# A change to a kernel

A Trainium2 kernel in raw Bass. Each change is traced through the code before it is run; then its result is given, and at the end why.

## The inputs

From the reference program:

~~~python
D_MODEL = 1024
BATCH = 1
SEQ = 512
DEPTH = 2
HEAD_DIM = 64
ATTN_HEADS = 8
ATTN_KV_HEADS = 2
ATTN_GROUP = ATTN_HEADS // ATTN_KV_HEADS
WINDOW = 128
ATTN_BLOCK = 128
ROPE_THETA = 10000.0
RET_HEADS = 4
RET_DK = 64
RET_DV = 64
RET_CHUNK = 128
GLA_HEADS = 4
GLA_DK = 32
GLA_DV = 64
GLA_CHUNK = 64
GLA_GATE_RANK = 16
GLA_GATE_NORMALIZER = 16.0
EPS = 1e-6
ATTN_W = ATTN_HEADS * HEAD_DIM
RET_W = RET_HEADS * RET_DV
GLA_W = GLA_HEADS * GLA_DV
D_MIX = ATTN_W + RET_W + GLA_W
IN_SIZES = (
    ATTN_HEADS * HEAD_DIM, ATTN_KV_HEADS * HEAD_DIM, ATTN_KV_HEADS * HEAD_DIM, ATTN_W,
    RET_HEADS * RET_DK, RET_HEADS * RET_DK, RET_HEADS * RET_DV, RET_W,
    GLA_HEADS * GLA_DK, GLA_HEADS * GLA_DK, GLA_HEADS * GLA_DV, GLA_W,
    GLA_GATE_RANK,
)
D_IN = sum(IN_SIZES)
IN_SPLITS = [int(s) for s in np.cumsum(IN_SIZES)[:-1]]
GRID_W = 64
CTX_LEN = 256
Q_BLOCK = 128
NEG_INF = -1e30
A_Q_HEADS = 8
A_KV_HEADS = 2
A_GROUP = A_Q_HEADS // A_KV_HEADS
B_HEADS = 8
def setup_inputs(seed=0):
    out = dict(first_inputs(seed))
    for name, value in second_inputs(seed + 1).items():
        if name != "x":
            out[name + "_2"] = value
    return out
def setup_inputs(seed=0):
    import zlib
    import numpy as np
    out = dict(_drawn_inputs(seed))
    spreads = {}
    factors = {'b_mod': 2.86,
     'pre_norm_gain': 3.553,
     'post_norm_gain': 6.371,
     'attn_sinks': 8.0,
     'gla_gate_b': 8.0,
     'gla_norm_gain': 8.0,
     'ev_sink_2': 8.0,
     'ev_q_norm_2': 6.237,
     'od_qk_norm_2': 8.0,
     'od_lambda_2': 8.0,
     'od_subln_2': 2.746}
    for name, (base, spread) in spreads.items():
        noise = np.random.default_rng([zlib.crc32(name.encode()), seed]).standard_normal(out[name].shape)
        drawn = base * np.exp(spread * noise) if base else spread * noise
        out[name] = __import__('jax').numpy.asarray(drawn.astype(out[name].dtype))
    for name, factor in factors.items():
        out[name] = (out[name] * factor).astype(out[name].dtype)
    return out
~~~

## The kernel

This version passes the check below. Parts that the changes do not touch are left out, as marked.

~~~python
from contextlib import ExitStack
import math
import numpy as np
import concourse.bass as bass
from concourse import mybir
F32 = mybir.dt.float32
F32R = mybir.dt.float32r
BF16 = mybir.dt.bfloat16
I32 = mybir.dt.int32
U32 = mybir.dt.uint32
ALU = mybir.AluOpType
ACT = mybir.ActivationFunctionType
AX = mybir.AxisListType.X
P = 128
D = 1024
KT = D // P
S = 512
CTX = 256
XT = S // P
CT = CTX // P
TOK = S + CTX
DEPTH = 2
EPS = 1e-6
NEG = -1e30
HALF = 512
# ... lines 26 to 36 left out
    at, cols = 0, {}
# ... lines 38 to 41 left out
STATIC_COLS, STATIC_W = _layout([("ident", P), ("ones", P)])
# ... lines 43 to 57 left out
    src, dst = np.arange(P)[:, None], np.arange(P)[None, :]
# ... lines 59 to 65 left out
    part = np.arange(P)[:, None] // 64
# ... lines 67 to 84 left out
        half = width // 4
# ... lines 86 to 91 left out
        for name, parts in (("cos", cos), ("sin", sin)):
# ... lines 93 to 96 left out
    def __init__(self, sem):
        self.sem, self.planned = sem, 0
    def plan(self, n):
        before = self.planned
        self.planned += n
        return before
class Steps:
    def __init__(self, eng, sem):
        self.eng, self.sem, self.n = eng, sem, 0
    def mark(self, ins):
        self.n += 1
        ins.then_inc(self.sem, 1)
        return self.n
    def chain(self, ins):
        self.eng.wait_ge(self.sem, self.mark(ins))
def build(nc, a, out):
    with ExitStack() as ctx:
        base = (nc.sbuf_base + 31) // 32 * 32
        room = nc.sbuf_usable_end - base
        place = [0]
        def at(name, shape, dt, offset):
            assert offset + int(np.prod(shape[1:])) * mybir.dt.size(dt) <= room, (name, offset)
            return nc.alloc_sbuf_tensor_at(name, shape, dt, offset=base + offset)
        def static(name, shape, dt=F32):
            t = at(name, shape, dt, place[0])
            place[0] += (int(np.prod(shape[1:])) * mybir.dt.size(dt) + 31) // 32 * 32
            return t
        def region(start):
            where = [start]
            def take(name, shape, dt=F32):
                t = at(name, shape, dt, where[0])
                where[0] += (int(np.prod(shape[1:])) * mybir.dt.size(dt) + 31) // 32 * 32
                return t
            take.where = where
            return take
        def signal(name):
            return Signal(ctx.enter_context(nc.semaphore(name)))
        ps = ctx.enter_context(nc.psum_tensor("ps", [P, 8, HALF], F32))
        X = static("x_tokens", [P, XT + CT, D])
        ht_at = place[0]
        HT = static("h_transposed", [P, 2, KT, TOK], F32R)
# ... lines 138 to 141 left out
        aux_at = place[0]
# ... lines 143 to 145 left out
        gate_rows = static("gate_rows", [P, 4, D])
        mod_cols = static("mod_columns", [P, 8, KT, 2])
        c_raw = static("c_raw", [P, 3, KT])
# ... lines 149 to 155 stand in the diff
        identb = static("ident_bf16", [P, P], BF16)
        window = static("window_bf16", [P, 2 * P], BF16)
        small_at, SMALL = place[0], 5696
        arena = small_at + SMALL
        ident = con[:, slice(*STATIC_COLS["ident"])]
        ones = con[:, slice(*STATIC_COLS["ones"])]
# ... lines 162 to 174 stand in the diff
        w_hi_ready, w_lo_ready, w_used = signal("w_hi_ready"), signal("w_lo_ready"), signal("w_used")
        phase_done = signal("phase_done")
        out_landed = signal("out_landed")
        dve_step, act_step, pool_step = signal("dve_step"), signal("act_step"), signal("pool_step")
        units_done = {"act": 0, "pool": 0, "pe": 0}
        phases_done = {"pe": 0, "act": 0, "dve": 0, "pool": 0}
        def phase_end(eng, name):
            phases_done[name] += 1
# ... lines 183 to 189 stand in the diff
        stream = []
        ring = {"weight": [], "mod": []}
        def ring_slot(sp, kind):
            u = len(stream)
            if u >= 4:
                before, n = stream[u - 4]
                sp.wait_ge((w_lo_ready if before == "weight" else mod_unit).sem, n + 1)
# ... lines 197 to 203 left out
        def weights_high(act, k, n):
            i = units_done["act"]
            units_done["act"] += 1
            u = ring["weight"][i]
            act.wait_ge(w_landed[u % 4].sem, 16 * (u // 4 + 1))
            if i >= 2:
                act.wait_ge(w_used.sem, i - 1)
            act.activation(w_hi[:, i % 2, 0:k * n], w_raw[:, u % 4, 0:k * n], ACT.Copy).then_inc(w_hi_ready.sem, 1)
        def weights_low(pool, k, n):
            i = units_done["pool"]
            units_done["pool"] += 1
            u = ring["weight"][i]
            pool.wait_ge(w_hi_ready.sem, i + 1)
            pool.tensor_tensor(w_lo[:, i % 2, 0:k * n], w_raw[:, u % 4, 0:k * n],
                               w_hi[:, i % 2, 0:k * n].bitcast(F32), ALU.subtract).then_inc(w_lo_ready.sem, 1)
# ... lines 219 to 228 left out
        mod_unit, mod_summed, mod_turned, mod_kept = (signal(n) for n in ("mod_unit", "mod_summed", "mod_turned", "mod_kept"))
        mod_ready = signal("mod_bias_cleared")
        turns_before = []
        class ModJob:
# ... lines 233 to 288 left out
            def turn(self, pe):
                pe.wait_ge(mod_summed.sem, self.k + 1)
                for r in range(self.turns):
                    m = self.turn0 + r
                    if m >= 2:
                        pe.wait_ge(mod_kept.sem, m - 1)
# ... lines 295 to 302 left out
            def keep(self, act):
# ... lines 304 to 315 stand in the diff
                    for n, kind, gain, targets in vectors for half in range(2)]
        class Modulation:
            def __init__(self, jobs, other_loads):
                self.jobs, self.other_loads = jobs, other_loads
# ... lines 320 to 333 left out
            def scalar(self, act):
                for job in self.jobs:
# ... lines 336 to 421 stand in the diff
                    weights_high(act, 2, HALF)
# ... lines 423 to 431 left out
        class MixTransposed:
# ... lines 433 to 463 left out
            def vector(self, dve):
                for g, (kt, tiles) in enumerate(self.groups):
# ... lines 466 to 471 left out
                    ins.then_inc(ht_low.sem, 1)
# ... lines 473 to 476 left out
        acc_ready, acc_free = signal("acc_ready"), signal("acc_free")
        class Linear:
            def __init__(self, w, chunks, dst, mods=()):
                self.w, self.chunks, self.dst = w, chunks, dst
                self.mods = list(mods) + [[]] * (len(chunks) - len(mods))
                self.a0 = acc_ready.plan(sum(len(t) - 1 for _, _, t in chunks))
                self.f0 = acc_free.plan(sum(len(t) for _, _, t in chunks))
# ... lines 484 to 494 stand in the diff
                            jobs[0].load(sp, q)
# ... lines 496 to 498 left out
            def scalar(self, act):
                before = []
                for c, ((c0, n, tiles), jobs) in enumerate(zip(self.chunks, self.mods)):
                    steps = self.beside["act"].get(c, [])
                    for q in range(4):
                        if c or q >= 2:
# ... lines 505 to 510 stand in the diff
                    before = jobs
                for job in before:
                    job.keep(act)
# ... lines 514 to 523 stand in the diff
                    for q in range(4):
# ... lines 525 to 528 left out
            def tensor(self, pe):
                first = 0
                for (c0, n, tiles), jobs in zip(self.chunks, self.mods):
                    for q in range(4):
                        w = weights_use(pe, 2, n)
# ... lines 534 to 539 stand in the diff
                                kt = 2 * q + j
                                if first == 0 and i == 0:
                                    wait_features(pe, self.source, kt)
                                ins = matmul3(pe, ps[:, i % 6, 0:n], [HT[:, s, kt, t * P:(t + 1) * P] for s in range(2)],
                                              [w[s][:, j, :] for s in range(2)], start=(kt == 0), stop=(kt == KT - 1))
                            if q == 3 and t != tiles[-1]:
                                ins.then_inc(acc_ready.sem, 1)
                        ins.then_inc(w_used.sem, 1)
# ... lines 548 to 550 left out
                    first += len(tiles)
# ... lines 552 to 597 stand in the diff
                pass
# ... lines 599 to 602 left out
        class Attention:
            TURN_BANK, SUM_BANK = 7, 6
# ... lines 605 to 649 left out
            def wait(self, eng, s, count):
                if count > 0:
                    eng.wait_ge(s.sem, self.b[s] + count)
# ... lines 653 to 814 left out
                    ins = dve.tensor_scalar(x["dst"], sums, self.st[:, 5, r:r + 1], None, ALU.mult)
                elif x["kind"] == "gated":
                    self.wait(dve, s_norm, 2 * s + 2)
                    ins = dve.tensor_tensor(x["dst"], sums, x["other"], ALU.mult)
                else:
                    ins = dve.tensor_copy(x["dst"], sums)
# ... lines 821 to 873 left out
            def square(self, act, s):
                o = self.order[s]
                self.wait(act, s_out, s + 1)
                self.wait(act, s_squared, o)
                act.activation(self.squares[3], self.steps[s]["dst"], ACT.Square, accum_out=self.squares[0][:, o:o + 1]).then_inc(s_squared.sem, 1)
# ... lines 879 to 895 left out
        def turn(srcs):
            return [("turn", s.shape[1], i * P, s) for i, s in enumerate(srcs)]
        class Pieces:
            def __init__(self, groups, pool=None):
                self.groups, self.pool = groups, pool
                self.t0 = made.plan(len(groups))
                self.kept = []
                free = 0
                for g in groups:
                    if "mask" in g or free % 2:
                        s = kept_v
                    else:
                        s = kept_a
                    free += "mask" not in g
                    self.kept.append((s, s.plan(1) + 1))
# ... lines 911 to 942 left out
                            ins = eng.tensor_scalar(dst, src, group["scale"], None, ALU.mult)
# ... lines 944 to 956 left out
            def __init__(self, act=None, dve=None, pool=None, sp=None):
                none = lambda eng: None
                self.scalar, self.vector, self.gpsimd, self.sync = act or none, dve or none, pool or none, sp or none
# ... lines 960 to 962 left out
        f_out, f_added = signal("ffn_out_ready"), signal("ffn_out_added")
# ... lines 964 to 970 stand in the diff
                self.w_in, self.w_out, self.T = w_in, w_out, tiles
# ... lines 972 to 980 left out
                for p, part in enumerate(self.parts):
# ... lines 982 to 984 left out
                    for h in range(2):
                        u += len(part)
                        self.out_unit[p, h] = self.w0 + u
# ... lines 988 to 993 stand in the diff
                for p, part in enumerate(self.parts):
# ... lines 995 to 1017 left out
            def scalar(self, act):
                n, before = self.T * P, None
                w, k = self.segs[0][1], len(self.segs)
                for p, part in enumerate(self.parts):
                    for g in part:
# ... lines 1023 to 1029 left out
                        act.wait_ge(w_used.sem, self.gate_unit[g])
# ... lines 1031 to 1035 left out
                    for i in range(2 * len(part)):
                        weights_high(act, 2, HALF)
                        if i == 1:
                            self.split_hidden(act, before, True)
                            before = None
# ... lines 1041 to 1049 stand in the diff
                    for g in part:
                        if g:
# ... lines 1052 to 1057 left out
                        before = g
                    for i in range(2 * len(part)):
                        weights_low(pool, 2, HALF)
                        if i == 1:
# ... lines 1062 to 1068 stand in the diff
                    for g in part:
                        for _ in range(3 if len(part) == 3 else 4):
                            if units:
                                job, q = units.pop(0)
                                job.sum(dve, q)
                        self.wait(dve, f_silu, g + 1)
                        dve.wait_ge(w_used.sem, self.up_unit[g])
                        self.wait(dve, f_low, 2 * g)
                        for a in range(2):
                            view = lambda z: z[:, a, 0:n].rearrange("p (s w) -> p s w", w=w)
# ... lines 1079 to 1086 stand in the diff
                            else:
                                dve.wait_ge(w_used.sem, self.out_unit[p, h])
                            if p == 0:
                                ins = dve.tensor_copy(y, ps[:, t, :])
                            else:
# ... lines 1092 to 1097 stand in the diff
                    for g in part:
                        for what, free in ((0, f_silu), (4, f_full)):
                            for half in range(2):
                                w = weights_use(pe, 4, GROUP)
                                if half == 0:
                                    self.wait(pe, free, g if free is f_silu else 2 * g)
                                    if what and p and g == part[0] and self.mods[p - 1]:
                                        job = self.mods[p - 1][-1]
                                        pe.wait_ge(mod_kept.sem, job.turn0 + job.turns)
                                for a in range(2):
                                    for s, (c0, n) in enumerate(self.segs):
                                        bank = what + a * k + s
                                        if half == 0 and p and g == part[0] and bank < self.T:
                                            self.wait(pe, f_added, i - self.T + bank + 1)
# ... lines 1112 to 1147 left out
        take = region(arena)
# ... lines 1149 to 1154 left out
        turns = at("turns", [P, XT, 2, 64], F32, take.where[0] - 2 * XT * 2 * 64 * 4 - 640 * 4)
        angle = at("angle", [P, XT, 2, 64], F32, aux_at)
        take = region(aux_at)
# ... lines 1158 to 1187 left out
        take = region(ht_at)
# ... lines 1189 to 1197 left out
        take = region(ht_at)
# ... lines 1199 to 1207 left out
        take = region(levels_at)
# ... lines 1209 to 1214 left out
        schedule = []
# ... lines 1216 to 1223 left out
            def sp(eng):
                for dst, src in early:
                    eng.dma_start(dst, src, allow_slow_non_contiguous=True).then_inc(early_landed.sem, 16)
# ... lines 1227 to 1289 left out
            def sp(eng):
                if l:
                    sp_waits_phase(eng, barrier)
                for dst, src in small_loads:
                    eng.dma_start(dst, src, allow_slow_non_contiguous=True).then_inc(load_in.sem, 16)
# ... lines 1295 to 1313 left out
                def step(eng):
                    eng.wait_ge(sines_ready.sem, 3)
                    linear.wait_copied(eng, chunk)
                    for t in range(XT):
                        x = P1[:, t, c0:c1]
                        dve_s.chain(rotate(eng, dve_s, x, x, cos1[:, t, which], sin1[:, t, which], (c1 - c0) // 64, 1, 32, rope_tmp_one))
                return step
            def silu_columns(c0, n, chunk, t):
                def step(eng):
                    linear.wait_copied(eng, chunk)
                    x = P1[:, t, c0:c0 + n]
                    eng.activation(x, x, ACT.Silu)
# ... lines 1326 to 1476 left out
            def __init__(self):
                n = len(LEVELS)
                self.b = {s: s.plan(n) for s in (g_sub, g_ref, g_fac, g_ql, g_kl)}
                self.b[g_mm], self.b[g_cp] = g_mm.plan(n + 1), g_cp.plan(n + 1)
            def wait(self, eng, s, n):
                if n > 0:
                    eng.wait_ge(s.sem, self.b[s] + n)
# ... lines 1484 to 1545 left out
        take = region(arena)
# ... lines 1547 to 1552 left out
        take = region(ht_at)
        rope_p2 = at("rope_tmp_pool_two", [P, 64], F32, EV_END)
        latent_junk = at("latent_squares", [P, 384], F32, EV_END + 4 * 64)
        take = region(ht_at)
# ... lines 1557 to 1560 left out
        take = region(ht_at)
# ... lines 1562 to 1567 left out
        take = region(arena)
        PO = take("proj_odd", [P, XT + CT, OD_IN])
        rope_tmp_odd = take("rope_tmp_odd", [P, 640])
        take = region(ht_at)
# ... lines 1572 to 1602 left out
            def sp(eng):
                sp_waits_phase(eng, barrier)
                for dst, src in small_loads:
                    eng.dma_start(dst, src, allow_slow_non_contiguous=True).then_inc(load_in.sem, 16)
# ... lines 1607 to 1748 left out
        def layer_odd():
            g = lambda i: a["norm_g_2"][1, i]
            small_loads = [
                (con2[:, :], a["two"]),
                (qk_gain[:, :, :], a["od_qk_norm_2"][0].partition_broadcast(P)),
# ... lines 1754 to 1765 stand in the diff
                                   lambda t, c0, n: PO[:, t, c0:c0 + n], [[job] for job in jobs]))
            linear = schedule[-1]
            parts = [(t, 0, 10) if t < XT else (t, 8, 10) for t in allt]
            m0, r0 = ms_ready.plan(1), rstd_ready.plan(4)
            def lambda_sums(eng):
                eng.wait_ge(load_in.sem, loaded)
# ... lines 1772 to 1774 left out
                eng.tensor_reduce(lam_sum[:, :], lam_prod[:, :, :], AX, ALU.add).then_inc(lambda_summed.sem, 1)
# ... lines 1776 to 1790 left out
                def step(eng):
                    c = slice(15 * i, 15 * i + 15)
                    eng.wait_ge(ms_ready.sem, m0 + 1)
                    eng.tensor_tensor(headr[:, c], headms[:, c], half64[:, c], ALU.pow).then_inc(rstd_ready.sem, 1)
# ... lines 1795 to 1808 left out
            def rotate_diff(c0, chunk):
                def step(eng):
                    linear.wait_copied(eng, chunk)
                    for t in xt:
# ... lines 1813 to 1818 stand in the diff
            groups = []
# ... lines 1820 to 1855 left out
        schedule.append(Work(act=lambda eng: eng.wait_ge(x_landed.sem, 16 * XT)))
# ... lines 1857 to 1920 left out
~~~

## The check

Each version is built for the chip and then run in the instruction-level simulator with its race detector on. The run must end, and the outputs must be finite and agree with the reference within bounds. A version can fail by a data race, a semaphore race, a deadlock, NaN or inf, wrong values, a read of memory that it has not written, or a refusal by the build. The simulator fills memory that was never written with NaN and refuses most reads of bytes that still belong to an earlier tile. The race detector takes semaphore waits and drains, with what follows from them, as order. Queue order serves between TensorE's matmuls and transposes, except in the row-tile case below; on another engine it does not order a compute instruction's write after an earlier compute instruction's read, whatever the distance. It also counts as data races, when nothing orders them, two engines on one PSUM bank and 32-partition quadrant, reads included; two matmuls from different row tiles of one tiling mode into one bank and quadrant; and two Pool instructions in which different Q7 cores both read or both write the same 16 partitions, the cores being counted from each operand's start partition. A wait on an engine's compute instruction covers its earlier compute instructions. Most reads of SBUF or PSUM bytes last written under another tensor's name are refused, padding included.

## Change 1, to the kernel above

~~~diff
--- before.py
+++ after.py
@@ -149,7 +149,7 @@
         c_act = static("c_act", [P, 2, KT, 2])
         mod_bias = static("mod_bias", [P, 2, HALF])
         mod_gain = static("mod_gain", [P, HALF])
-        sumsq = static("sumsq", [P, 2, 8])
+        sumsq = static("sumsq", [P, 3, 8])
         meansq = static("meansq", [P, 2, 8])
         rstd = static("rstd", [P, 32])
         minus_half = static("minus_half", [P, 32])
@@ -162,13 +162,17 @@
         mod_acc_aux = at("mod_acc_aux", [P, 2, 2, HALF], F32, aux_at + 2 * D * 2)
         mod_acc_gates = at("mod_acc_gates", [P, 2, 2, HALF], F32, gate_rows_at)
         take = region(arena)
-        xn = take("x_normed", [P, XT + CT, D])
-        junk = take("square_junk", [P, D])
-        h_full = take("h_full", [P, 2, HALF])
+        take("y_room", [P, XT + CT, D])
+        square_junk = take("square_junk", [P, D])
+        h_full = take("h_full", [P, 4, HALF])
+        row_scales = take("row_scales", [P, XT + CT, P])
+        y_junk = take("y_square_junk", [P, HALF])
+        ffn_y_junk = at("ffn_y_square_junk", [P, HALF], F32, aux_at)
+        ffn_square_junk = at("ffn_square_junk", [P, D], F32, aux_at + D * 4)
+        ffn_row_scales = at("ffn_row_scales", [P, XT + CT, P], F32, aux_at + 2 * D * 4)
         take = region(arena)
         Y = take("y_tokens", [P, XT + CT, D])
         act_t = take("ffn_hidden", [P, 2, 6, TOK], F32R)
-        res_junk = at("residual_junk", [P, D], F32, arena + (XT + CT) * D * 4)
         dve_s = act_s = pool_s = None
         load_in = signal("inputs_landed")
         w_landed = [signal(f"w_landed{i}") for i in range(4)]
@@ -183,7 +187,9 @@
             eng.drain().then_inc(phase_done.sem, 1)
             eng.wait_ge(phase_done.sem, 4 * phases_done[name])
         def flows(phase):
-            return isinstance(phase, (NormTransposed, MixTransposed)) or isinstance(phase, FirstWeights) or (isinstance(phase, Residual) and not phase.last)
+            if isinstance(phase, (Linear, FeedForward)):
+                return phase.residual is not None
+            return isinstance(phase, (NormTransposed, MixTransposed, FirstWeights)) or (isinstance(phase, Residual) and not phase.last)
         def sp_waits_phase(sp, n):
             assert not (n and flows(schedule[n - 1]))
             sp.wait_ge(phase_done.sem, 4 * sum(not flows(p) for p in schedule[:n]))
@@ -304,12 +310,14 @@
                 for r in range(self.turns):
                     m = self.turn0 + r
                     act.wait_ge(mod_turned.sem, m + 1)
+                    root = 1.0 if self.kind == "shift" else D ** 0.5
                     if self.kind == "gate":
-                        ins = act.activation(gate_rows[:, self.targets[r], self.half * HALF:(self.half + 1) * HALF], ps[:, 6 + m % 2, :], ACT.Copy)
+                        ins = act.activation(gate_rows[:, self.targets[r], self.half * HALF:(self.half + 1) * HALF], ps[:, 6 + m % 2, :],
+                                             ACT.Copy, scale=root)
                     else:
                         n = len(self.conds)
                         ins = act.activation(mod_cols[:, self.targets[0], 4 * self.half:4 * self.half + 4, 0:n].rearrange("p j r -> p r j"),
-                                             ps[:, 6 + m % 2, 0:4 * n].rearrange("p (r j) -> p r j", j=4), ACT.Copy)
+                                             ps[:, 6 + m % 2, 0:4 * n].rearrange("p (r j) -> p r j", j=4), ACT.Copy, scale=root)
                     ins.then_inc(mod_kept.sem, 1)
         def mod_jobs(w, bias, vectors, conds, acc):
             return [ModJob(w, bias, kind, gain, conds, targets, half, n * D + half * HALF, acc)
@@ -336,86 +344,125 @@
                     job.keep(act)
             def gpsimd(self, pool):
                 pass
-        sq_ready, ms_ready, rstd_ready, xn_ready = (signal(n) for n in ("squares_ready", "meansq_ready", "rstd_ready", "xn_ready"))
+        sq_ready, ms_ready, rstd_ready, scales_ready = (signal(n) for n in ("squares_ready", "meansq_ready", "rstd_ready", "row_scales_ready"))
         ht_turned, ht_high, ht_full, ht_low = (signal(n) for n in ("ht_turned", "ht_high", "ht_full", "ht_low"))
+        ht_turned_ctx = signal("ht_turned_ctx")
         def wait_features(pe, source, kt):
             pe.wait_ge(ht_low.sem, source.g0 + (kt + 1) * len(source.groups) // KT)
         def wait_bank(pe, source, bank):
             if bank in source.bank_done:
                 pe.wait_ge(source.bank_signal.sem, source.bank_done[bank])
-        x_added = signal("x_added")
-        def row_rstd(pool, which, t, squares):
-            pool.wait_ge(sq_ready.sem, squares)
-            ms = meansq[:, which, t:t + 1]
-            pool_s.chain(pool.tensor_scalar(ms, sumsq[:, which, t:t + 1], 1.0 / D, EPS, ALU.mult, ALU.add))
-            pool.tensor_tensor(rstd[:, 8 * which + t:8 * which + t + 1], ms, minus_half[:, 0:1], ALU.pow).then_inc(rstd_ready.sem, 1)
+        x_added, y_squared, y_rstd = signal("x_added"), signal("y_squared"), signal("y_rstd_ready")
         class NormTransposed:
-            def __init__(self, with_ctx, shift, scale, prime, sp=None):
-                self.prime, self.sp = prime, sp
-                self.before = schedule[-1]
-                self.added = self.before.x0 if isinstance(self.before, Residual) else None
+            def __init__(self, with_ctx, shift, scale, prime):
+                self.prime = prime
+                self.host, self.added, self.ahead = None, None, []
                 self.T = XT + (CT if with_ctx else 0)
+                self.order = list(range(self.T))
+                if isinstance(schedule[-1], Residual):
+                    before = schedule[-1]
+                    before.norm, self.host, self.added = self, before.host, before
+                    self.ahead = list(range(before.T, self.T))
+                    self.order = self.ahead + list(range(before.T))
+                ffn = isinstance(self.host, FeedForward)
+                self.junk, self.diag = (ffn_square_junk, ffn_row_scales) if ffn else (square_junk, row_scales)
+                self.place = {t: i for i, t in enumerate(self.order)}
                 self.shift, self.scale = shift, scale
                 self.q0, self.r0 = sq_ready.plan(self.T), rstd_ready.plan(self.T)
-                self.x0 = xn_ready.plan(self.T)
+                self.x0 = scales_ready.plan(self.T)
                 kinds = [(0, range(0, XT)), (1, range(XT, XT + CT))][:1 + with_ctx]
                 self.groups = [(kt, r, tiles) for kt in range(KT) for r, tiles in kinds]
-                self.t0 = ht_turned.plan(len(self.groups))
+                self.t0, self.tc0 = ht_turned.plan(KT), ht_turned_ctx.plan(KT * with_ctx)
                 self.g0 = ht_low.plan(len(self.groups))
                 self.h0 = ht_high.plan(len(self.groups))
                 self.f0 = ht_full.plan(len(self.groups))
-                self.bank_signal = ht_full
-                self.bank_done = {b: self.f0 + len(self.groups) - 8 + b + 1 for b in range(8)}
+                if with_ctx:
+                    x_banks, ctx_banks = [4, 5, 7, 0, 2, 3, 4, 5], [6, 6, 1, 1, 6, 6, 7, 7]
+                    self.spot = {(kt, 0): (x_banks[kt], 0) for kt in range(KT)}
+                    self.spot.update({(kt, 1): (ctx_banks[kt], kt % 2 * CT * P) for kt in range(KT)})
+                else:
+                    self.spot = {(kt, 0): (kt, 0) for kt in range(KT)}
+                self.bank_signal, self.bank_done = ht_full, {}
+                for g, (kt, r, tiles) in enumerate(self.groups):
+                    self.bank_done[self.spot[kt, r][0]] = self.f0 + g + 1
+            def square(self, act, t):
+                if self.added is not None and t not in self.ahead:
+                    act.wait_ge(x_added.sem, self.added.x0 + t + 1)
+                i = self.place[t]
+                if i:
+                    act.wait_ge(sq_ready.sem, self.q0 + i)
+                act.activation(self.junk[:, :], X[:, t, :], ACT.Square, accum_out=sumsq[:, 2, t:t + 1]).then_inc(sq_ready.sem, 1)
+            def factor(self, pool, t):
+                pool.wait_ge(sq_ready.sem, self.q0 + self.place[t] + 1)
+                pool.tensor_scalar(rstd[:, 8 + t:9 + t], sumsq[:, 2, t:t + 1], D * EPS, -0.5, ALU.add, ALU.pow).then_inc(rstd_ready.sem, 1)
+            def diagonal(self, act, t):
+                act.wait_ge(rstd_ready.sem, self.r0 + self.place[t] + 1)
+                act.activation(self.diag[:, t, :], ident, ACT.Copy, scale=rstd[:, 8 + t:9 + t]).then_inc(scales_ready.sem, 1)
             def scalar(self, act):
-                for _ in range(2):
-                    weights_high(act, *self.prime)
-                for step in range(self.T + 1):
-                    t = step
-                    if t < self.T:
-                        if self.added is not None and t < self.before.T:
-                            act.wait_ge(x_added.sem, self.added + t + 1)
-                        act.wait_ge(sq_ready.sem, self.q0 + t)
-                        act.activation(junk[:, :], X[:, t, :], ACT.Square, accum_out=sumsq[:, 1, t:t + 1]).then_inc(sq_ready.sem, 1)
-                    t = step - 1
-                    if t >= 0:
-                        act.wait_ge(rstd_ready.sem, self.r0 + t + 1)
-                        act.activation(xn[:, t, :], X[:, t, :], ACT.Copy, scale=rstd[:, 8 + t:9 + t]).then_inc(xn_ready.sem, 1)
+                if self.added is None:
+                    for step in range(self.T + 1):
+                        if step < self.T:
+                            self.square(act, step)
+                        if step == self.T:
+                            weights_high(act, *self.prime)
+                        if step:
+                            self.diagonal(act, step - 1)
+                weights_high(act, *self.prime)
                 for g, (kt, r, tiles) in enumerate(self.groups):
                     n = len(tiles) * P
                     act.wait_ge(ht_full.sem, self.f0 + g + 1)
-                    act.activation(HT[:, 0, kt, tiles[0] * P:tiles[0] * P + n], h_full[:, g % 2, 0:n], ACT.Copy).then_inc(ht_high.sem, 1)
+                    act.activation(HT[:, 0, kt, tiles[0] * P:tiles[0] * P + n], h_full[:, g % 4, 0:n], ACT.Copy).then_inc(ht_high.sem, 1)
             def vector(self, dve):
                 for g, (kt, r, tiles) in enumerate(self.groups):
                     n = len(tiles) * P
-                    dve.wait_ge(ht_turned.sem, self.t0 + g + 1)
-                    if g >= 2:
-                        dve.wait_ge(ht_low.sem, self.g0 + g - 1)
-                    dve.tensor_scalar(h_full[:, g % 2, 0:n], ps[:, g % 8, 0:n], mod_cols[:, self.scale, kt, r:r + 1],
+                    bank, c0 = self.spot[kt, r]
+                    dve.wait_ge((ht_turned_ctx if r else ht_turned).sem, (self.tc0 if r else self.t0) + kt + 1)
+                    if g >= 4:
+                        dve.wait_ge(ht_low.sem, self.g0 + g - 3)
+                    dve.tensor_scalar(h_full[:, g % 4, 0:n], ps[:, bank, c0:c0 + n], mod_cols[:, self.scale, kt, r:r + 1],
                                       mod_cols[:, self.shift, kt, r:r + 1], ALU.mult, ALU.add).then_inc(ht_full.sem, 1)
             def gpsimd(self, pool):
-                weights_low(pool, *self.prime)
-                for t in range(self.T):
-                    row_rstd(pool, 1, t, self.q0 + t + 1)
+                if self.added is None:
+                    for t in range(self.T):
+                        self.factor(pool, t)
                 weights_low(pool, *self.prime)
                 for g, (kt, r, tiles) in enumerate(self.groups):
+                    if g == 2 * len(self.groups) // KT:
+                        weights_low(pool, *self.prime)
                     n = len(tiles) * P
                     hi = HT[:, 0, kt, tiles[0] * P:tiles[0] * P + n]
                     pool.wait_ge(ht_full.sem, self.f0 + g + 1)
                     pool.wait_ge(ht_high.sem, self.h0 + g + 1)
-                    pool.tensor_tensor(HT[:, 1, kt, tiles[0] * P:tiles[0] * P + n], h_full[:, g % 2, 0:n], hi.bitcast(F32),
+                    pool.tensor_tensor(HT[:, 1, kt, tiles[0] * P:tiles[0] * P + n], h_full[:, g % 4, 0:n], hi.bitcast(F32),
                                        ALU.subtract).then_inc(ht_low.sem, 1)
+            def turn(self, pe, t, kts, first, last):
+                pe.wait_ge(scales_ready.sem, self.x0 + self.place[t] + 1)
+                r = int(t >= XT)
+                for kt in kts:
+                    bank, c0 = self.spot[kt, r]
+                    if first:
+                        first(bank)
+                    col = c0 + (t - (XT if r else 0)) * P
+                    ins = pe.matmul(ps[:, bank, col:col + P], X[:, t, kt * P:(kt + 1) * P], self.diag[:, t, :], start=True, stop=True)
+                    if last:
+                        ins.then_inc((ht_turned_ctx if r else ht_turned).sem, 1)
             def tensor(self, pe):
-                for g, (kt, r, tiles) in enumerate(self.groups):
-                    if g >= 8:
-                        pe.wait_ge(ht_full.sem, self.f0 + g - 7)
-                    for i, t in enumerate(tiles):
-                        if kt == 0:
-                            pe.wait_ge(xn_ready.sem, self.x0 + t + 1)
-                        ins = pe.transpose(ps[:, g % 8, i * P:(i + 1) * P], xn[:, t, kt * P:(kt + 1) * P], ident)
-                    ins.then_inc(ht_turned.sem, 1)
+                free = lambda bank: self.host.bank_free(pe, bank) if self.host is not None else None
+                xt, ct = list(range(XT)), list(range(XT, self.T))
+                if not ct:
+                    for t in xt:
+                        self.turn(pe, t, range(KT), free if t == 0 else None, t == xt[-1])
+                    return
+                for tiles, kts in sorted(((xt, range(6)), (ct, range(4))), key=lambda z: self.place[z[0][0]]):
+                    for t in tiles:
+                        self.turn(pe, t, kts, free if t == tiles[0] else None, t == tiles[-1])
+                full = lambda kt, r: pe.wait_ge(ht_full.sem, self.f0 + 2 * kt + r + 1)
+                for tiles, kts, read in ((xt, (6,), [(0, 0)]), (xt, (7,), [(1, 0)]), (ct, (4, 5), [(0, 1), (1, 1)]), (ct, (6, 7), [(2, 0)])):
+                    full(*read[-1])
+                    for t in tiles:
+                        self.turn(pe, t, kts, None, t == tiles[-1])
             def sync(self, sp):
-                if self.sp:
-                    self.sp(sp)
+                pass
         class FirstWeights:
             def scalar(self, act):
                 for _ in range(2):
@@ -484,11 +531,28 @@
                 self.w0 = w_used.plan(4 * len(chunks))
                 self.residual = None
                 self.source = schedule[-1]
-                self.beside = {"dve": {}, "act": {}, "pool": {}}
+                self.beside = {"dve": {}, "act": {}, "pool": {}, "sp": {}}
+            def wait_sums(self, eng, c, i):
+                if i < len(self.chunks[c][2]) - 1:
+                    eng.wait_ge(acc_ready.sem, self.a0 + sum(len(t) - 1 for _, _, t in self.chunks[:c]) + i + 1)
+                else:
+                    eng.wait_ge(w_used.sem, self.w0 + 4 * (c + 1))
+            def bank_free(self, pe, bank):
+                n = sum(len(t) for _, _, t in self.chunks)
+                if bank < 6:
+                    i = max(i for i in range(n) if i % 6 == bank) if bank < n else None
+                    if i is not None:
+                        pe.wait_ge(acc_free.sem, self.f0 + i + 1)
+                        pe.wait_ge(y_squared.sem, self.residual.y0 + i + 1)
+                elif any(self.mods):
+                    job = [job for jobs in self.mods for job in jobs][-1]
+                    pe.wait_ge(mod_kept.sem, job.turn0 + job.turns)
             def wait_copied(self, eng, c):
                 eng.wait_ge(acc_free.sem, self.f0 + sum(len(t) for _, _, t in self.chunks[:c + 1]))
             def sync(self, sp):
-                for (c0, n, tiles), jobs in zip(self.chunks, self.mods):
+                for c, ((c0, n, tiles), jobs) in enumerate(zip(self.chunks, self.mods)):
+                    for step in self.beside["sp"].get(c, []):
+                        step(sp)
                     for q in range(4):
                         weights_load(sp, self.w[q * 256:(q + 1) * 256, c0:c0 + n], 2, n)
                         if len(jobs) == 1:
@@ -505,6 +569,10 @@
                             weights_high(act, 2, n)
                         if q < len(steps):
                             steps[q](act)
+                        if q == 0 and c and self.residual:
+                            for t in tiles:
+                                self.wait_sums(act, 0, t)
+                                self.residual.square(act, 0, t, ps[:, t % 6, 0:n])
                         if q == 1:
                             for job in before:
                                 job.keep(act)
@@ -514,10 +582,10 @@
                 for step in self.beside["act"].get(len(self.chunks), []):
                     step(act)
                 if self.residual:
-                    T = self.residual.T
-                    for t in range(T):
-                        act.wait_ge(acc_free.sem, self.f0 + T + t + 1)
-                        self.residual.square(act, t, res_junk[:, :])
+                    def sums(t):
+                        self.wait_sums(act, 1, t)
+                        return ps[:, (self.residual.T + t) % 6, :]
+                    self.residual.scalar_tail(act, sums)
             def gpsimd(self, pool):
                 for c, (c0, n, tiles) in enumerate(self.chunks):
                     steps = self.beside["pool"].get(c, [])
@@ -534,6 +602,8 @@
                         for i, t in enumerate(tiles, first):
                             if q == 0 and i >= 6:
                                 pe.wait_ge(acc_free.sem, self.f0 + i - 5)
+                                if self.residual:
+                                    pe.wait_ge(y_squared.sem, self.residual.y0 + i - 5)
                             elif q == 0:
                                 wait_bank(pe, self.source, i)
                             for j in range(2):
@@ -552,46 +622,85 @@
                     for job in jobs:
                         job.turn(pe)
             def vector(self, dve):
-                i = ready = 0
+                i = 0
                 for c, ((c0, n, tiles), jobs) in enumerate(zip(self.chunks, self.mods)):
                     for job in jobs:
                         for q in range(4):
                             job.sum(dve, q)
                     for step in self.beside["dve"].get(c, []):
                         step(dve)
-                    for t in tiles:
-                        if t != tiles[-1]:
-                            ready += 1
-                            dve.wait_ge(acc_ready.sem, self.a0 + ready)
+                    if self.residual:
+                        def gated(t, c=c, c0=c0, n=n):
+                            self.wait_sums(dve, c, t)
+                            gate = gate_rows[:, self.residual.gates[t], c0:c0 + n]
+                            dve.tensor_tensor(self.dst(t, c0, n), ps[:, (c * self.residual.T + t) % 6, 0:n], gate, ALU.mult).then_inc(acc_free.sem, 1)
+                        if c:
+                            self.residual.vector_tail(dve, gated)
                         else:
-                            dve.wait_ge(w_used.sem, self.w0 + 4 * (c + 1))
+                            for t in tiles:
+                                gated(t)
+                        continue
+                    for j, t in enumerate(tiles):
+                        self.wait_sums(dve, c, j)
                         dve.tensor_copy(self.dst(t, c0, n), ps[:, i % 6, 0:n]).then_inc(acc_free.sem, 1)
                         i += 1
-        y_gated = signal("y_gated")
         class Residual:
             def __init__(self, gates, last=False):
-                self.gates, self.T, self.last = gates, len(gates), last
-                self.q0, self.r0, self.x0 = sq_ready.plan(self.T), rstd_ready.plan(self.T), x_added.plan(self.T)
-                self.y0 = y_gated.plan(self.T)
-                schedule[-1].residual = self
-            def square(self, act, t, junk):
-                if t:
-                    act.wait_ge(sq_ready.sem, self.q0 + t)
-                act.activation(junk, Y[:, t, :], ACT.Square, accum_out=sumsq[:, 0, t:t + 1]).then_inc(sq_ready.sem, 1)
+                self.gates, self.T, self.last, self.norm = gates, len(gates), last, None
+                self.host = schedule[-1]
+                self.host.residual = self
+                self.junk = ffn_y_junk if isinstance(self.host, FeedForward) else y_junk
+                self.y0, self.x0 = y_squared.plan(2 * self.T), x_added.plan(self.T)
+                self.r0 = y_rstd.plan(self.T)
+            def square(self, act, half, t, src):
+                i = half * self.T + t
+                if i:
+                    act.wait_ge(y_squared.sem, self.y0 + i)
+                act.activation(self.junk[:, :], src, ACT.Square, accum_out=sumsq[:, half, t:t + 1]).then_inc(y_squared.sem, 1)
+            def factor(self, pool, t):
+                pool.wait_ge(y_squared.sem, self.y0 + self.T + t + 1)
+                ms = meansq[:, 0, t:t + 1]
+                pool_s.chain(pool.tensor_scalar(ms, sumsq[:, 0, t:t + 1], sumsq[:, 1, t:t + 1], D * EPS, ALU.add, ALU.add))
+                pool.tensor_tensor(rstd[:, t:t + 1], ms, minus_half[:, 0:1], ALU.pow).then_inc(y_rstd.sem, 1)
+            def add(self, dve, t):
+                dve.wait_ge(y_rstd.sem, self.r0 + t + 1)
+                dve.scalar_tensor_tensor(out=X[:, t, :], in0=Y[:, t, :], scalar=rstd[:, t:t + 1], in1=X[:, t, :],
+                                         op0=ALU.mult, op1=ALU.add).then_inc(x_added.sem, 1)
+            def vector_tail(self, dve, second_half, gate=None):
+                for step in range(self.T + 1):
+                    if step < self.T:
+                        second_half(step)
+                    if step:
+                        if gate:
+                            gate(step - 1)
+                        self.add(dve, step - 1)
+            def scalar_tail(self, act, second_half):
+                norm = self.norm
+                for t in norm.ahead if norm else []:
+                    norm.square(act, t)
+                for step in range(self.T + 2):
+                    if step < self.T:
+                        self.square(act, 1, step, second_half(step))
+                    if norm and step == 0:
+                        for t in norm.ahead:
+                            norm.diagonal(act, t)
+                    if norm and step == self.T:
+                        weights_high(act, *norm.prime)
+                    if norm and 0 <= step - 1 < self.T:
+                        norm.square(act, step - 1)
+                    if norm and step >= 2:
+                        norm.diagonal(act, step - 2)
             def gpsimd(self, pool):
-                for t in range(self.T):
-                    row_rstd(pool, 0, t, self.q0 + t + 1)
+                norm = self.norm
+                for t in norm.ahead if norm else []:
+                    norm.factor(pool, t)
+                for step in range(self.T + 1):
+                    if step < self.T:
+                        self.factor(pool, step)
+                    if norm and step:
+                        norm.factor(pool, step - 1)
             def vector(self, dve):
-                for step in range(self.T + 1):
-                    t = step
-                    if t < self.T:
-                        dve.tensor_tensor(Y[:, t, :], Y[:, t, :], gate_rows[:, self.gates[t], :], ALU.mult).then_inc(y_gated.sem, 1)
-                    t = step - 1
-                    if t >= 0:
-                        dve.wait_ge(y_gated.sem, self.y0 + t + 1)
-                        dve.wait_ge(rstd_ready.sem, self.r0 + t + 1)
-                        dve.scalar_tensor_tensor(out=X[:, t, :], in0=Y[:, t, :], scalar=rstd[:, t:t + 1], in1=X[:, t, :],
-                                                 op0=ALU.mult, op1=ALU.add).then_inc(x_added.sem, 1)
+                pass
             def tensor(self, pe):
                 pass
             def scalar(self, act):
@@ -964,7 +1073,6 @@
         GROUP = 256
         GROUPS = FFN // GROUP
         silu_t = at("ffn_silu", [P, 2, TOK], F32, aux_at)
-        ffn_junk = at("ffn_square_junk", [P, D], F32, aux_at + D * 4)
         full_t = at("ffn_full", [P, 2, TOK], F32, aux_at + 2 * TOK * 4)
         class FeedForward:
             def __init__(self, w_in, w_out, tiles, mods=((), (), (), ())):
@@ -988,6 +1096,12 @@
             def wait(self, eng, s, n):
                 if n > 0:
                     eng.wait_ge(s.sem, self.b[s] + n)
+            def bank_free(self, pe, bank):
+                if bank < self.T:
+                    self.wait(pe, f_added, (2 * len(self.parts) - 1) * self.T + bank + 1)
+                elif self.mods[-1]:
+                    job = self.mods[-1][-1]
+                    pe.wait_ge(mod_kept.sem, job.turn0 + job.turns)
             def mod_units(self, p):
                 return [(job, q) for job in self.mods[p] for q in range(4)]
             def sync(self, sp):
@@ -1041,9 +1155,14 @@
                         if i == len(part) + 1:
                             for job in self.mods[p]:
                                 job.keep(act)
+                last = (2 * len(self.parts) - 2) * self.T
                 for t in range(self.T):
-                    self.wait(act, f_added, (2 * len(self.parts) - 1) * self.T + t + 1)
-                    self.residual.square(act, t, ffn_junk[:, :])
+                    self.wait(act, f_added, last + t + 1)
+                    self.residual.square(act, 0, t, Y[:, t, 0:HALF])
+                def sums(t):
+                    self.wait(act, f_added, last + self.T + t + 1)
+                    return Y[:, t, HALF:D]
+                self.residual.scalar_tail(act, sums)
             def gpsimd(self, pool):
                 before = None
                 for part in self.parts:
@@ -1062,7 +1181,7 @@
                             self.split_hidden(pool, before, False)
                             before = None
             def vector(self, dve):
-                w, k, i = self.segs[0][1], len(self.segs), 0
+                w, k = self.segs[0][1], len(self.segs)
                 n = self.T * P
                 for p, part in enumerate(self.parts):
                     units = self.mod_units(p)
@@ -1079,8 +1198,8 @@
                             dve.tensor_tensor(view(full_t), ps[:, 4 + a * k:4 + (a + 1) * k, 0:w], view(silu_t), ALU.mult)\
                                .then_inc(f_full.sem, 1)
                     for h in range(2):
-                        for t in range(self.T):
-                            i += 1
+                        def add(t, p=p, h=h):
+                            i = (2 * p + h) * self.T + t + 1
                             y = Y[:, t, h * HALF:(h + 1) * HALF]
                             if t < self.T - 1:
                                 self.wait(dve, f_out, i - (2 * p + h))
@@ -1092,6 +1211,18 @@
                                 self.wait(dve, f_added, i - 2 * self.T)
                                 ins = dve.tensor_tensor(y, y, ps[:, t, :], ALU.add)
                             ins.then_inc(f_added.sem, 1)
+                        def gate(t, h=h):
+                            z = slice(h * HALF, (h + 1) * HALF)
+                            dve.wait_ge(y_squared.sem, self.residual.y0 + h * self.T + t + 1)
+                            dve.tensor_tensor(Y[:, t, z], Y[:, t, z], gate_rows[:, self.residual.gates[t], z], ALU.mult)
+                        if part is self.parts[-1] and h:
+                            self.residual.vector_tail(dve, add, gate)
+                            continue
+                        for t in range(self.T):
+                            add(t)
+                        if part is self.parts[-1]:
+                            for t in range(self.T):
+                                gate(t)
             def tensor(self, pe):
                 k, i = len(self.segs), 0
                 for p, part in enumerate(self.parts):
@@ -1754,12 +1885,12 @@
                 (lam_in[:, :, :], a["od_lambda_2"][0].partition_broadcast(P)),
                 (sub_gain[:, :], a["od_subln_2"][0].rearrange("(p o) -> p o", o=1)),
             ]
-            barrier, loaded = len(schedule) - 1, load_in.plan(16 * len(small_loads)) + 16 * len(small_loads)
+            before, loaded = schedule[-1], load_in.plan(16 * len(small_loads)) + 16 * len(small_loads)
             def sp(eng):
-                sp_waits_phase(eng, barrier)
+                eng.wait_ge(x_added.sem, before.x0 + before.T)
                 for dst, src in small_loads:
                     eng.dma_start(dst, src, allow_slow_non_contiguous=True).then_inc(load_in.sem, 16)
-            schedule.append(NormTransposed(True, 4, 5, (2, HALF), sp))
+            schedule.append(NormTransposed(True, 4, 5, (2, HALF)))
             allt, xt = range(XT + CT), range(XT)
             jobs = mods_two(1, [(2, "gate", g(1), [0]), (5, "gate", g(3), [2])], 1)
             schedule.append(Linear(a["od_w_in_2"][0], [(0, 512, xt), (512, 256, allt), (768, 512, xt), (1280, 512, allt), (1792, 512, allt)],
@@ -1813,6 +1944,7 @@
                         x = PO[:, t, c0:c0 + HALF]
                         dve_s.chain(rotate(eng, dve_s, x, x, *tables(64, t), 8, 2, 16, rope_tmp_odd))
                 return step
+            linear.beside["sp"] = {1: [sp]}
             linear.beside["act"] = {2: [lambda_exp]}
             linear.beside["dve"] = {1: [lambda_sums], 2: [head_squares], 3: [lambda_total, rotate_diff(768, 2)], 4: [norm_heads, rotate_diff(1280, 3)]}
             linear.beside["pool"] = {3: [head_rstd(i) for i in range(4)]}
~~~

### Trace

1. The diff, in order.
- `sumsq` grows to three rows.
- The arena drops `xn` for `y_room`, and gains `square_junk`, a four-deep `h_full`, `row_scales`, `y_junk` and three aliases at `aux_at`.
- `flows` now returns true for a `Linear` or `FeedForward` with a residual, so the barrier after it goes.
- `ModJob.keep` scales by sqrt(D).
- `NormTransposed` turns X by matmul against diagonals. It gets `spot` banks, `ht_turned_ctx`, `scales_ready` and `ht_full` waits.
- `Linear` gets `wait_sums`, `bank_free`, an sp `beside`, ACT squares straight from PSUM and DVE gating straight from PSUM. PE gets an added `y_squared` wait.
- `Residual` moves into its host through `scalar_tail` and `vector_tail`; only gpsimd remains in its own phase.
- `FeedForward` gets `bank_free`, two half squares, gating and tails.
- `layer_odd` moves its small loads to chunk 1 and waits `x_added`.

2. Arithmetic of the norm. Does the scale still match? `factor` computes (sumsq + D*EPS)^-0.5, which is the old rstd divided by sqrt(D). The missing sqrt(D) is in `root` for scale columns and gate rows; shift keeps 1.0. For Y, `sumsq[:, 0]` and `sumsq[:, 1]` hold the two halves and D*EPS is added once. The values agree.

3. New arena names. `y_room` is 6*1024*4 = 24576 bytes, so `square_junk` is at 24576, `h_full` at 28672, `row_scales` at 36864 and `y_junk` at 39936 to 41984. `act_t` covers 24576 to 61440. After a feed-forward host, `h_full` lands on `act_t`. DVE writes `h_full` only after `ht_turned`, and that increment is on a PE matmul issued after the last read of `act_t`. A wait on an engine's compute instruction covers its earlier compute instructions, so this closes.

4. The aliases at `aux_at`. `ffn_y_junk` is 0 to 2048 and `ffn_square_junk` is 4096 to 8192, over `silu_t` (0 to 6144) and `full_t` (6144 to 12288). ACT writes them after an `f_added` wait of the last part. DVE issues that after its last read of `silu_t`, and PE's outputs depend on the split of `full_t`. Ordered.

5. Are modulation columns complete when the norm reads them, now that the barrier is gone? `bank_free` waits `mod_kept` for banks 6 and 7 when the host has mods. Without context, tile 0 walks banks 0 to 7 before tile 3 increments `ht_turned`. With context, tile 0 meets bank 7 at kt = 2, again before the increment. DVE reads `mod_cols` after that increment. Closed.

6. Deadlock in a residual `Linear`, T = 4, two chunks, i = 0..7. PE at i = 6 waits `acc_free` 2 - 1 = 1 (i - 5) and `y_squared` 1. ACT makes that square after the high half of chunk 1's first unit. That unit needs a `w_used` count from chunk 0 and the `w_landed` of its own load. Nothing comes back to PE's chunk 1, so no cycle appears.

7. What orders the two readers of an accumulator bank? The DVE closure is
`self.wait_sums(dve, c, t)`, then `dve.tensor_tensor(self.dst(t, c0, n), ps[:, (c * self.residual.T + t) % 6, 0:n], gate, ALU.mult).then_inc(acc_free.sem, 1)`.
The ACT side is
`self.wait_sums(act, 0, t)`, then `self.residual.square(act, 0, t, ps[:, t % 6, 0:n])`.
For c = 0, t = 0 both wait `acc_ready` at a0 + 1 and both read bank 0 on all 128 partitions. For t = 1 both wait a0 + 2 and read bank 1. For t = 3, the last tile, both wait `w_used` at w0 + 4 and read bank 3.

8. Could another wait order them? `square` adds only `y_squared` at y0 + i, which is ACT's own count. Before t = 0, ACT has `weights_high` of chunk 1 q = 0, with waits on `w_landed` and `w_used`; neither comes from DVE. A printed `beside` step or `keep` puts no `acc_free` wait here either, since `keep` runs at q = 1 and waits for `mod_turned`. On DVE, chunk 0 runs `gated(t)` with no `y_squared` wait. Only PE waits on both `acc_free` and `y_squared`, which protects a later write and leaves the two reads unordered against each other. The removed text had ACT wait `acc_free` and read `Y` in SBUF, so no PSUM read by ACT existed there.

9. The second half, c = 1. `sums(t)` does `self.wait_sums(act, 1, t)` and returns `ps[:, (T + t) % 6, :]`: bank 4 for t = 0, bank 5 for t = 1, bank 0 for t = 2, bank 1 for t = 3. `vector_tail` calls `gated(t)` on the same banks. Its `add(t - 1)` waits `y_rstd` for tile t - 1, so it follows square(1, t - 1), but gated(t) comes before any wait on square(1, t). The pair for tile t stays unordered.

10. Is a pair of reads harmful? The Trainium skill's PSUM page states that two different engines on one bank and 32-partition quadrant collide, ScalarE read with VectorE read included, and readers mostly get wrong data. The check counts the same as a data race.

11. Feed-forward for contrast. There ACT squares `Y` from SBUF after `f_added`, and `gate` waits `y_squared` before overwriting Y. That path is ordered, and its banks are read by DVE alone.

12. The odd loads moved to chunk 1 wait for `x_added`; their consumers `lambda_sums` and `norm_heads` start at chunk 1 or later. `lambda_sums` prints a wait on `load_in`. The rest of those consumers is left out and decides nothing.

13. Weighing. Steps 7 to 9 give a same-bank read by ACT and DVE for tiles of every residual-bearing `Linear`, with no path in either direction, independent of timing as far as a happens-before detector is concerned. No printed line suggests a build refusal, a cycle or an unwritten read earlier. The expected first failure is the race detector's report of a PSUM bank conflict.

Verdict before the run: it fails with a data race (chance of passing: 6 in 100).

### Result

The version was refused by the build.

~~~text
AssertionError: tensor_scalar on nc.gpsimd: op0=add and op1=pow must each be one of bypass, add, subtract, mult, max, min, is_equal, is_gt, is_ge, is_le, is_lt, the Pool engine's TENSOR_SCALAR op set (neuron-cc: NCC_IXCG966 "Instruction engine check failed (Pool)"; a bit-vector op pair is a Vector-engine-only form there, NCC_IBIR766). not_equal and the bit-vector ops run on nc.vector.tensor_scalar; divide, pow, mod and abs_max on neither engine's tensor_scalar
  line 2024, in build: @block.gpsimd
  line 2029, in _: phase.gpsimd(pool)
  line 427, in gpsimd: self.factor(pool, t)
  line 397, in factor: pool.tensor_scalar(rstd[:, 8 + t:9 + t], sumsq[:, 2, t:t + 1], D * EPS, -0.5, ALU.add, ALU.pow).then_inc(rstd_ready.sem, 1)
~~~

## Trying a fix

The message refuses `NormTransposed.factor`: `pool.tensor_scalar` with add and pow, while the Pool set lacks pow. The change fused what `row_rstd` did in two instructions. A repair needs a chained add, then `tensor_tensor` with `minus_half`, as `Residual.factor` has; no other printed Pool `tensor_scalar` uses pow. Races stand behind it. Steps 7 to 9 found the shared accumulator reads; `acc_free` orders ACT behind DVE and makes `Y` complete before `add`. Context pairs share a bank: `turn` increments after kt 4 and then writes kt 5 into bank 6, while `vector` may already read kt 4; it must await both. In the feed-forward tail, `gate` writes `Y` and `add` reads it on DVE, since `y_gated` was removed; `dve_s.chain` restores that wait.

~~~diff
--- before.py
+++ after.py
@@ -395,5 +395,7 @@
             def factor(self, pool, t):
                 pool.wait_ge(sq_ready.sem, self.q0 + self.place[t] + 1)
-                pool.tensor_scalar(rstd[:, 8 + t:9 + t], sumsq[:, 2, t:t + 1], D * EPS, -0.5, ALU.add, ALU.pow).then_inc(rstd_ready.sem, 1)
+                ms = meansq[:, 1, t:t + 1]
+                pool_s.chain(pool.tensor_scalar(ms, sumsq[:, 2, t:t + 1], D * EPS, None, ALU.add))
+                pool.tensor_tensor(rstd[:, 8 + t:9 + t], ms, minus_half[:, 0:1], ALU.pow).then_inc(rstd_ready.sem, 1)
             def diagonal(self, act, t):
                 act.wait_ge(rstd_ready.sem, self.r0 + self.place[t] + 1)
@@ -417,5 +419,5 @@
                     n = len(tiles) * P
                     bank, c0 = self.spot[kt, r]
-                    dve.wait_ge((ht_turned_ctx if r else ht_turned).sem, (self.tc0 if r else self.t0) + kt + 1)
+                    dve.wait_ge((ht_turned_ctx if r else ht_turned).sem, self.tc0 + kt // 2 * 2 + 2 if r else self.t0 + kt + 1)
                     if g >= 4:
                         dve.wait_ge(ht_low.sem, self.g0 + g - 3)
@@ -572,5 +574,5 @@
                         if q == 0 and c and self.residual:
                             for t in tiles:
-                                self.wait_sums(act, 0, t)
+                                act.wait_ge(acc_free.sem, self.f0 + t + 1)
                                 self.residual.square(act, 0, t, ps[:, t % 6, 0:n])
                         if q == 1:
@@ -584,5 +586,5 @@
                 if self.residual:
                     def sums(t):
-                        self.wait_sums(act, 1, t)
+                        act.wait_ge(acc_free.sem, self.f0 + self.residual.T + t + 1)
                         return ps[:, (self.residual.T + t) % 6, :]
                     self.residual.scalar_tail(act, sums)
@@ -1215,5 +1217,5 @@
                             z = slice(h * HALF, (h + 1) * HALF)
                             dve.wait_ge(y_squared.sem, self.residual.y0 + h * self.T + t + 1)
-                            dve.tensor_tensor(Y[:, t, z], Y[:, t, z], gate_rows[:, self.residual.gates[t], z], ALU.mult)
+                            dve_s.chain(dve.tensor_tensor(Y[:, t, z], Y[:, t, z], gate_rows[:, self.residual.gates[t], z], ALU.mult))
                         if part is self.parts[-1] and h:
                             self.residual.vector_tail(dve, add, gate)
~~~

The Pool pair uses an op form the kernel already had, and row 1 of `meansq` is free. ACT's new waits name DVE reads that need nothing from those squares, and `gated(t)` precedes `add(t - 1)`, so no cycle shows. The context waits of 2, 4, 6 and 8 need only earlier `ht_full` counts. The remaining risk is an overlap or a missing order in left-out lines, such as the odd loads or the arena aliases, which the build refusal kept from showing. Chance of passing: 62 in 100.

The patched version passed the check.

The run confirms that the build accepts the two-step power and that the checker passes the whole; it ran nothing on a chip. No run tested the four ordering hunks alone. The patch cures the refusal, and gives up the fused Pool instruction and ACT's reads beside DVE's. The forecast's "need nothing from those squares" is too wide: from `i = 6`, chunk 1's sums wait through PE on `y_squared` for chunk 0 squares. DVE also issues chunk 1's `gated(t)` after `add(t - 2)`, whose `y_rstd` needs ACT's second-half square of tile t - 2. ACT issues all of these squares before the wait in question, so there is still no cycle.

## Why change 1 failed

The rule comes from the message: each op of a Pool `tensor_scalar` must be in its list. It is checked while instructions are emitted, so no semaphore or data order matters. Before the change, `row_rstd` kept to the rule: `ALU.mult, ALU.add` went through `tensor_scalar`, and the power through `pool.tensor_tensor`.

On a chip. The build refuses this version, so no program exists and nothing reaches a chip.

The trace in hindsight. Step 2 wrote out the power and checked only the algebra, never whether Pool's `tensor_scalar` accepts `ALU.pow`. Step 13 then said that no printed line suggests a build refusal. The deleted `row_rstd` and the new `Residual.factor` both take `pow` through `tensor_tensor`; that pointed at the line to check.

Steps 7 to 9 name a second fault, which stands in the printed code but which no run reported, because the build stopped first. The patched version has ACT wait `acc_free` before both squares.

Step 11 is false in calling the feed-forward path ordered. In `vector_tail`, `self.add(dve, step - 1)` has only `y_rstd` waited on, and that count does not follow the gate. The Trainium skill's VectorE page says that the DRAIN does not make a same-engine read after write safe.

The trace also never asked whether PE still writes a context bank when DVE reads it: `ctx_banks` puts each pair of `kt` values in one bank, and the count for the first rises before PE has written the last tile's part of the second.

To carry over. When a change fuses two instructions into one two-op form, check each op against the set which that engine's instruction accepts before checking the algebra. An op that passes in `tensor_tensor` is not thereby legal in `tensor_scalar`.
